# Attention, gated recurrence and spatial gating trunk with Strassen-Winograd products

A Trainium2 kernel in Tile, and a series of changes to it. Each change is traced through the code, then its result is given.

The kernel runs two residual blocks over 1024 tokens: normalised input, grouped attention and a gated recurrence with an output product, then a gated layer with group-wise spatial mixing and a second output product. The float32 operands of `mm3` are split into a high and a low part, and it sums three matmuls per product into PSUM. `winograd` forms each output product from seven block products over two halves of the contraction, in 14 turns; `operands(s + 1)` prepares a turn's splits before turn `s` issues its matmuls. Tiles come from pools with a fixed number of slots per tag, of which `big` (tag `m`, 16 slots) is the largest. PE is scheduled in code order throughout, and other engines are put in code order in the stretches marked by `tc.manual_schedule`; semaphores follow from tracked accesses.

## The inputs

The reference program's inputs, by name, type and shape:

~~~text
x: float32 [1, 1024, 1024]
norm_a: float32 [1, 1024]
w_in_a: float32 [1, 1024, 4352]
conv_w: float32 [1, 4, 1024]
conv_b: float32 [1, 1024]
gate_a_w: float32 [1, 8, 128, 128]
gate_a_b: float32 [1, 1024]
gate_x_w: float32 [1, 8, 128, 128]
gate_x_b: float32 [1, 1024]
lru_lambda: float32 [1, 1024]
q_norm_g: float32 [1, 64]
k_norm_g: float32 [1, 64]
sinks: float32 [1, 16]
w_out_a: float32 [1, 2048, 1024]
rel_bias: float32 [32, 16]
norm_c: float32 [1, 1024]
w_in_c: float32 [1, 1024, 6144]
ln_v_g: float32 [1, 2048]
ln_v_b: float32 [1, 2048]
spatial_w: float32 [1, 8, 128, 128]
spatial_b: float32 [1, 8, 128]
w_out_c: float32 [1, 2048, 1024]
~~~

## The kernel

This version passes the check below. Parts that the changes do not touch are left out, as marked.

~~~python
import math
from contextlib import ExitStack
import numpy as np
import concourse.bass as bass
import concourse.tile as tile
from concourse import mybir
from concourse.masks import make_identity
from concourse._compat import with_exitstack
F32 = mybir.dt.float32
F32R = mybir.dt.float32r
AF = mybir.ActivationFunctionType
ALU = mybir.AluOpType
AX = mybir.AxisListType
ET = mybir.EngineType
P = 128
S = 1024
D = 1024
NT = S // P
KT = D // P
HD = 64
NH = 16
NKV = 2
EPS = 1e-6
SPLIT_STEPS = {2: 7, 3: 8, 4: 9, 6: 10}
NEG = -1.0e30
C_ZA, C_GA, C_Q, C_K, C_V, C_GB = 0, 1024, 2048, 3072, 3200, 3328
W_IN_A = 4352
GW = 2048
NDIST = 383
R_CONV_W, R_CONV_B, R_GAB, R_GXB, R_LAM = 0, 32, 40, 48, 56
N_ROWS = 64
def bc(ap, pos, n):
    dims = [list(d) for d in ap.ap]
    dims.insert(pos, [0, n])
    return bass.AP(tensor=ap.tensor, offset=ap.offset, ap=dims)
def flip(ap):
    dims = [list(d) for d in ap.ap]
    step, n = dims[-1]
    dims[-1] = [-step, n]
    return bass.AP(tensor=ap.tensor, offset=ap.offset + step * (n - 1), ap=dims)
def rows_bc(ap, n):
    return bass.AP(tensor=ap.tensor, offset=ap.offset, ap=[[0, P], [1, n]])
@with_exitstack
def trunk_kernel(
    ctx, tc, x, norm_a, w_in_a, conv_w, conv_b, gate_a_w, gate_a_b, gate_x_w, gate_x_b,
    lru_lambda, q_norm_g, k_norm_g, sinks, w_out_a, rel_bias, norm_c, w_in_c, ln_v_g,
    ln_v_b, spatial_w, spatial_b, w_out_c, onehot, out,
):
    nc = tc.nc
    ctx.enter_context(tc.manual_schedule(engines={ET.PE}))
    w_in_a, w_out_a, w_in_c, w_out_c = w_in_a[0], w_out_a[0], w_in_c[0], w_out_c[0]
    x, out = x[0], out[0]
    const = ctx.enter_context(tc.tile_pool(name="const", bufs=1))
    big = ctx.enter_context(tc.tile_pool(name="big", bufs=16))
    wpool = ctx.enter_context(tc.tile_pool(name="wpool", bufs=5))
    rawpool = ctx.enter_context(tc.tile_pool(name="rawpool", bufs=2))
    ps = ctx.enter_context(tc.tile_pool(name="ps", bufs=8, space=bass.MemoryType.PSUM))
    dram = ctx.enter_context(tc.tile_pool(name="dram", bufs=1, space=bass.MemoryType.DRAM))
    def bank(name):
        return ps.tile([P, 512], F32, tag="p", name=name)
    def big_tile(dt, name):
        return big.tile([P, 2048], dt, tag="m", name=name)
    specs = []
    index = {}
    def add_spec(key, src):
        index[key] = len(specs)
        specs.append(src)
    def cols_k4(w, kh, c0):
        return w[kh * 512:(kh + 1) * 512, c0:c0 + 256].rearrange("(k p) c -> p k c", p=P)
    def cols_k8(w, c0):
        return w[:, c0:c0 + P].rearrange("(k p) c -> p k c", p=P)
    def cols_k2(w, r0, c0):
        return w[r0:r0 + 256, c0:c0 + 512].rearrange("(k p) c -> p k c", p=P)
# ... lines 74 to 89 left out
    def fetch_weights(i):
        for j in range(len(raws), min(i, last_spec[0]) + 1):
            raws[j] = rawpool.tile([P, specs[j].shape[1], specs[j].shape[2]], F32, tag="raw", name=f"raw{j}")
            nc.sync.dma_start(out=raws[j], in_=specs[j])
    def load_weights(i, prefetch=True):
        for j in range(len(wtiles), min(i, last_spec[0]) + 1):
            fetch_weights(j)
            hi = wpool.tile(list(raws[j].shape), F32R, tag="wh", name=f"wh{j}")
            lo = wpool.tile(list(raws[j].shape), F32R, tag="wl", name=f"wl{j}")
            nc.scalar.copy(out=hi, in_=raws[j])
            nc.vector.tensor_tensor(out=lo, in0=raws[j], in1=hi.bitcast(F32), op=ALU.subtract)
            wtiles.append((hi, lo))
            if prefetch:
                fetch_weights(j + 2)
    def weight(*key):
        i = index[key]
        load_weights(i + ahead[0])
        return wtiles[i]
    def mm3(acc, lh, ll, rh, rl, first, last, shared=False):
        nc.tensor.matmul(acc, lhsT=lh, rhs=rh, start=first, stop=False, skip_group_check=shared)
        nc.tensor.matmul(acc, lhsT=lh, rhs=rl, start=False, stop=False, skip_group_check=shared)
        nc.tensor.matmul(acc, lhsT=ll, rhs=rh, start=False, stop=last, skip_group_check=shared)
    ident = const.tile([P, P], F32, name="ident")
    make_identity(nc, ident)
    half_neg = const.tile([P, 8], F32, name="half_neg")
    nc.vector.memset(half_neg, -0.5)
    pair_ones = const.tile([P, 2], F32, name="pair_ones")
# ... lines 117 to 119 left out
    def power_rsqrt(dst, mean, width, name):
        m = small.tile([P, width], F32, tag="rsq", name=name)
        nc.vector.tensor_scalar(out=m, in0=mean[0], scalar1=mean[1], scalar2=EPS, op0=ALU.mult, op1=ALU.add)
        nc.gpsimd.tensor_tensor(out=dst, in0=m, in1=half_neg[:, :width], op=ALU.pow)
    small = ctx.enter_context(tc.tile_pool(name="small", bufs=4))
    def norm_square(xt, t, pool):
        xs = pool.tile([P, D], F32, tag="x4k", name=f"nxs{t}", bufs=3)
        ss = small.tile([P, 1], F32, tag="nss", name=f"nss{t}")
        nc.scalar.activation(out=xs, in_=xt, func=AF.Square, accum_out=ss)
        return xs, ss
    def norm_root(ss, t):
        rs = small.tile([P, 1], F32, tag="nrs", name=f"nrs{t}")
        power_rsqrt(rs, (ss, 1.0 / D), 1, f"nm{t}")
        return rs
    def norm_rs(xt, t, pool):
        xs, ss = norm_square(xt, t, pool)
        return xs, norm_root(ss, t)
    def norm_mul(xt, xs, rs, gain, parts=1):
        n = D // parts
        for i in range(parts):
            sl = slice(i * n, (i + 1) * n)
            nc.vector.scalar_tensor_tensor(out=xs[:, sl], in0=xt[:, sl], scalar=rs, in1=gain[:, sl],
                                           op0=ALU.mult, op1=ALU.mult)
    def h_tiles(tag):
        return [[[big_tile(F32R, f"{tag}{part}{i}{j}").rearrange("p (k s) -> p k s", k=4) for j in range(2)]
                 for i in range(2)] for part in "hl"]
    def h_at(hs, k, s0, n):
        return hs[k // 4][s0 // 512][:, k % 4, s0 % 512:s0 % 512 + n]
    def norm_transpose(xs, name, hh, hl, t):
        for i in range(2):
            pt = bank(f"pt{name}_{i}")
            for k in range(4):
                nc.tensor.transpose(pt[:, k * P:(k + 1) * P], xs[:, (4 * i + k) * P:(4 * i + k + 1) * P], ident)
            src = pt.rearrange("p (k s) -> p k s", k=4)
            c0 = (t % 4) * P
# ... lines 155 to 158 left out
    def proj_stationary_w(acc, key, hh, hl, s0, k0=0, k1=8):
        wh, wl = weight(*key)
        for k in range(k0, k1):
            mm3(acc, wh[:, k, :], wl[:, k, :], h_at(hh, k, s0, 512), h_at(hl, k, s0, 512),
                k == 0, k == 7)
    hh, hl = h_tiles("h")
    cols = const.tile([P, N_ROWS], F32, name="cols")
    sink_bc = const.tile([P, NH], F32, name="sink_bc")
    gk2 = const.tile([P, HD], F32, name="gk2")
    c_full = const.tile([P, 8], F32, name="c_full")
    c_half = const.tile([P, 8], F32, name="c_half")
    rdram = dram.tile([NH, 384], F32, name="rdram")
    x1dram = dram.tile([S, D], F32, name="x1dram")
    vdram = dram.tile([8, P, NT, 256], F32, name="vdram")
    ydram = dram.tile([8, P, 2, S], F32, name="ydram")
    p0 = ExitStack()
    pre = p0.enter_context(tc.tile_pool(name="pre", bufs=1, reuse_waits="tile"))
    xps = {}
    def load_x(t):
        if t % 2 == 0:
            xps[t // 2] = big_tile(F32, f"xp{t // 2}").rearrange("p (t c) -> p t c", t=2)
        xt = xps[t // 2][:, t % 2, :]
        nc.sync.dma_start(out=xt, in_=x[t * P:(t + 1) * P, :])
        return xt
# ... lines 183 to 185 left out
    gain_a = pre.tile([P, D], F32, name="gain_a")
# ... lines 187 to 189 left out
    gq_bc = pre.tile([P, HD], F32, name="gq_bc")
    gk_bc = pre.tile([P, HD], F32, name="gk_bc")
# ... lines 192 to 195 left out
    v_tiles = [big_tile(F32R, f"vt{i}")[:, :1536].rearrange("p (b h c) -> p b h c", b=4, h=NKV) for i in range(2)]
    def kv_pass(t, w_part, h_part, first, last):
        if first:
            kst[t] = bank(f"pk{t}")
# ... lines 200 to 206 left out
    def kv_raw(t):
        kraw = pre.tile([P, 256], F32, tag="kraw", name=f"kraw{t}", bufs=2)
# ... lines 209 to 212 left out
        sq = pre.tile([P, P], F32, tag="ksq", name=f"ksq{t}", bufs=2)
        nc.vector.tensor_tensor(out=sq, in0=kraw[:, :P], in1=kraw[:, :P], op=ALU.mult)
        ss = small.tile([P, 2], F32, tag="kss", name=f"kss{t}")
        nc.vector.tensor_reduce(out=ss, in_=sq.rearrange("p (h d) -> p h d", d=HD), axis=AX.X, op=ALU.add)
        rs = small.tile([P, 2], F32, tag="krs", name=f"krs{t}")
# ... lines 218 to 220 left out
    def k_norm(t):
        kraw, rs = kst[t]
        kn = pre.tile([P, 2, HD], F32, tag="kn", name=f"kn{t}", bufs=2)
# ... lines 224 to 226 left out
        ks_h = pre.tile([P, 2, 2, HD], F32R, tag="ks_h", name=f"ks_h{t}", bufs=2)
        ks_l = pre.tile([P, 2, 2, HD], F32R, tag="ks_l", name=f"ks_l{t}", bufs=2)
# ... lines 229 to 240 left out
    def col(r0, n):
        return cols[:, r0 + n:r0 + n + 1]
    rel_ext = pre.tile([33, NH], F32, name="rel_ext")
    oh = pre.tile([33, NDIST + 1], F32, name="oh")
    rows = pre.tile([N_ROWS, P], F32, name="rows")
    nc.vector.memset(rel_ext, NEG)
    def load_consts():
        nc.sync.dma_start(out=sink_bc, in_=rows_bc(sinks[0], NH))
        nc.sync.dma_start(out=rel_ext[0:32, :], in_=rel_bias)
        nc.sync.dma_start(out=oh, in_=onehot)
        for r0, src in ((R_CONV_B, conv_b), (R_GAB, gate_a_b), (R_GXB, gate_x_b), (R_LAM, lru_lambda)):
            nc.sync.dma_start(out=rows[r0:r0 + 8, :], in_=src[0].rearrange("(k p) -> k p", p=P))
        nc.sync.dma_start(out=rows[R_CONV_W:R_CONV_W + 32, :],
                          in_=conv_w[0].rearrange("w (k p) -> (w k) p", p=P))
    def tail_consts():
        pb = bank("pb")
        nc.tensor.matmul(pb[:NH, :NDIST + 1], lhsT=rel_ext, rhs=oh, start=True, stop=True)
        rsb = pre.tile([NH, NDIST + 1], F32, name="rsb")
# ... lines 259 to 265 left out
    def gb_step(c, f, half, khalf):
        if yb[c] is None:
            yb[c] = big_tile(F32, f"yb{c}").rearrange("p (f s) -> p f s", f=2)
        if khalf == 0:
            gb_acc[0] = bank(f"gb{c}_{f}_{half}")
        acc = gb_acc[0]
        proj_stationary_w(acc, ("gb", 2 * c + f), hh, hl, half * 512, khalf * 4, khalf * 4 + 4)
        return (yb[c][:, f, half * 512:(half + 1) * 512], acc) if khalf == 1 else None
    def gb_silu(c):
        nc.scalar.activation(out=yb[c], in_=yb[c], func=AF.Silu)
    def gb_part(c, f, half):
        for kh in range(2):
            evac = gb_step(c, f, half, kh)
        nc.scalar.copy(out=evac[0], in_=evac[1])
    def decay_consts():
        lam = cols[:, R_LAM:R_LAM + 8]
        sp = [const.tile([P, 8], F32, name=f"sp{i}") for i in range(5)]
# ... lines 283 to 300 left out
    def norm_next(t):
        if t < NT:
            xsr[t] = norm_rs(xts[t], t, pre)
    def mul_next(t):
        if t < NT:
            norm_mul(xts[t], *xsr[t], gain_a, parts=2 if t < 2 else 1)
    def transpose_next(t):
        if t < NT:
            norm_transpose(xsr[t][0], t, hh, hl, t)
# ... lines 310 to 357 left out
    at = p1.enter_context(tc.tile_pool(name="at", bufs=2, reuse_waits="tile"))
# ... lines 359 to 361 left out
    def bias_tile(hp):
        if hp not in bias_tiles:
            bt = at.tile([P, 2, 256], F32, tag="bias", name=f"bias{hp}")
            src = bass.AP(tensor=rdram.tensor, offset=rdram.offset + hp * 2 * 384,
                          ap=[[1, P], [384, 2], [1, 256]])
            nc.sync.dma_start(out=bt, in_=src)
            bias_tiles[hp] = bt
        return bias_tiles[hp]
    q_state = {}
    def q_step(hc, j):
        c, half = divmod(hc, 2)
        p, kh = divmod(j, 2)
        if kh == 0:
            q_state["acc"] = bank(f"pq{hc}_{p}")
        proj_stationary_w(q_state["acc"], ("q", c, p), hh, hl, half * 512, kh * 4, kh * 4 + 4)
        return kh == 1
    def q_parts(hc, p):
        acc = q_state["acc"]
        if p == 0:
            q_state[hc] = at.tile([P, 4, 4, P], F32R, tag="qs", name=f"qs{hc}"), []
        qs = q_state[hc][0]
        def block(p0):
            return flip(acc[p0:p0 + HD, :].rearrange("p (b s) -> p b s", b=4))
        sq = at.tile([P, 4, P], F32, tag="sq", name=f"sq{hc}_{p}", bufs=1)
# ... lines 386 to 392 left out
    def q_stats(hc, p, sq):
# ... lines 394 to 396 left out
        m = small.tile([P, 8], F32, tag="qm", name=f"qm{hc}_{p}", bufs=2)
        rs = small.tile([P, 8], F32, tag="qrs", name=f"qrs{hc}_{p}", bufs=5)
        rms = small.tile([P, 8], F32, tag="qrms", name=f"qrms{hc}_{p}", bufs=5)
# ... lines 400 to 403 left out
    def att_bias(u):
        c, b = units[u]
        k0 = 0 if b else P
        e = at.tile([P, 4, 256], F32, tag="e", name=f"e{u}")
# ... lines 408 to 417 left out
    def att_s(u):
# ... lines 419 to 425 left out
        mx = small.tile([P, 4], F32, tag="mx", name=f"mx{u}")
        nm = small.tile([P, 4], F32, tag="nm", name=f"nm{u}")
        sums = small.tile([P, 4], F32, tag="sums", name=f"sums{u}")
# ... lines 429 to 445 left out
        es = small.tile([P, 4], F32, tag="es", name=f"es{u}")
        nc.vector.tensor_tensor(out=es, in0=sink_bc[:, 4 * c:4 * c + 4], in1=nm, op=ALU.add)
        st["nm"], st["sums"], st["es"] = nm, sums, es
    def att_exp(u):
        st = state[u]
        e = st["e"][:, :, st["k0"]:256]
        for h in range(4):
            nc.scalar.activation(out=e[:, h], in_=e[:, h], func=AF.Exp,
                                 bias=st["nm"][:, h:h + 1], accum_out=st["sums"][:, h:h + 1])
        nc.scalar.activation(out=st["es"], in_=st["es"], func=AF.Exp)
    def att_scale(u):
        st = state[u]
        e = st["e"][:, :, st["k0"]:256]
        den = small.tile([P, 4], F32, tag="den", name=f"den{u}")
        nc.vector.tensor_tensor(out=den, in0=st["sums"], in1=st["es"], op=ALU.add)
        nc.vector.reciprocal(out=den, in_=den)
        for h in range(4):
            nc.vector.tensor_scalar(out=e[:, h], in0=e[:, h], scalar1=den[:, h:h + 1], scalar2=None, op0=ALU.mult)
    def att_pt(u):
# ... lines 465 to 467 left out
        for half in range(0 if b else 1, 2):
# ... lines 469 to 471 left out
            ph = at.tile([P, 2, 2, P], F32R, tag=f"ph{half}", name=f"ph{u}_{half}", bufs=1)
            pl = at.tile([P, 2, 2, P], F32R, tag=f"pl{half}", name=f"pl{u}_{half}", bufs=1)
# ... lines 474 to 477 left out
    def att_pv(u):
# ... lines 479 to 492 left out
        ot = at.tile([P, 256], F32, tag="ot", name=f"ot{u}")
# ... lines 494 to 496 left out
    def att_out(u):
        c, b = units[u]
        acc, ot = state[u]["acc"], state[u]["ot"]
        nc.vector.tensor_tensor(out=ot[0:HD, :], in0=acc[0:HD, 0:256], in1=ot[0:HD, :], op=ALU.add)
        nc.vector.tensor_tensor(out=ot[HD:P, :], in0=acc[HD:P, 256:512], in1=ot[HD:P, :], op=ALU.add)
        y = yb[c][:, :, b * P:(b + 1) * P]
        nc.gpsimd.tensor_tensor(out=y, in0=flip(ot.rearrange("p (j s) -> p j s", j=2)), in1=y, op=ALU.mult)
        state[u] = None
    za0 = [None]
    mix_acc = {}
    def mix_a_part(n, kind, half, khalf):
        if khalf == 0:
            mix_acc[n, kind, half] = bank(f"{kind}{n}_{half}")
        proj_stationary_w(mix_acc[n, kind, half], (kind, n), hh, hl, half * 512, khalf * 4, khalf * 4 + 4)
    def mix_a_product(n, kind):
        for half in range(2):
            for kh in range(2):
                mix_a_part(n, kind, half, kh)
    def mix_a_first(b):
        if b == 0:
            za0[0] = big_tile(F32, "za0").rearrange("p (i s) -> p i s", i=2)
        i, half, kh = b // 4, (b // 2) % 2, b % 2
        mix_a_part(0, ("za", "ga")[i], half, kh)
        return (za0[0][:, i, half * 512:(half + 1) * 512], mix_acc[0, ("za", "ga")[i], half]) if kh else None
    NU = len(units)
# ... lines 522 to 531 left out
    for t in range(NU + 2):
# ... lines 533 to 567 left out
        if t >= 2:
            att_out(t - 2)
    manual.__exit__(None, None, None)
    p1.close()
    def load_x1(src, tiles):
        for i in range(len(tiles), len(tiles) + 2):
            xt = big_tile(F32, "x1").rearrange("p (t c) -> p t c", t=2)
            nc.sync.dma_start(out=xt, in_=src[i * 256:(i + 1) * 256, :].rearrange("(t p) c -> p t c", p=P))
            tiles.append(xt)
    def split_a(hi, lo, src):
        hi, lo = [part.rearrange("p (k s) -> p k s", k=2) for part in (hi, lo)]
        nc.scalar.copy(out=hi, in_=src)
        nc.vector.tensor_tensor(out=lo, in0=src, in1=hi.bitcast(F32), op=ALU.subtract)
        return hi, lo
    def split_b(src, name):
        hi = wpool.tile([P, 2, 512], F32R, tag="wh", name=f"wh_{name}")
        lo = wpool.tile([P, 2, 512], F32R, tag="wl", name=f"wl_{name}")
        nc.scalar.copy(out=hi, in_=src)
        nc.vector.tensor_tensor(out=lo, in0=src, in1=hi.bitcast(F32), op=ALU.subtract)
        return hi, lo
    def load_quarter(alloc, w, r0, nh):
        ts = []
        for j in range(2):
            ts.append(alloc(j))
            nc.sync.dma_start(out=ts[j], in_=cols_k2(w, r0 + 256 * j, nh * 512))
        return ts
    def raw_quarter(w, r0, nh, name):
        return load_quarter(lambda j: rawpool.tile([P, 2, 512], F32, tag="raw", name=f"{name}{j}"), w, r0, nh)
    def winograd(acc_tiles, pool_of, w, parts, b11, first_a, done, after, finish):
        sub, add = ALU.subtract, ALU.add
        plan = [(0, False, (0, 0)), (1, False, (0, 0)), (1, False, (1, 1)), (0, True, (0, 1)), (1, True, (0, 1)),
                (0, True, (1, 1)), (0, True, (1, 0))]
        turns = [(i, n) for i in range(3) for n in range(2)] + [(i, n) for n in range(2) for i in (3, 4)] + \
            [(i, n) for i in (5, 6) for n in range(2)]
        needs = [[], ["b21"], ["b12"], ["b22"], [], ["b11"], ["b21"]]
        t = [b11[0], None]
        b = {}
        xs = {}
        loaded = [0]
        def load_b(s):
            while loaded[0] <= min(s, len(turns) - 1):
                i, n = turns[loaded[0]]
                for name in needs[i]:
                    kh, nh = int(name[1]) - 1, int(name[2]) - 1
                    b[n, name] = load_quarter(
                        lambda j: pool_of().tile([P, 2, 512], F32, tag="braw", name=f"{name}_{i}{n}_{j}", bufs=4),
                        w, parts[n][0] + kh * 512, nh)
                if (i, n) == (1, 0):
                    t[1] = load_quarter(lambda j: pool_of().tile([P, 2, 512], F32, tag="t1", name=f"b11_{j}", bufs=2),
                                        w, parts[1][0], 0)
                loaded[0] += 1
        def combine(eng, dst, p, q, op):
            for j in range(2):
                eng.tensor_tensor(out=dst[j], in0=p[j], in1=q[j], op=op)
        def quarter(n, kh, h):
            return [parts[n][1](2 * kh + j)[:, :, h * 512:(h + 1) * 512] for j in range(2)]
        def sums_a(n, i):
            a11, a21, a12, a22 = [quarter(n, kh, h) for kh in range(2) for h in range(2)]
            if i == 1:
                xs[n] = [pool_of().tile([P, 2, 512], F32, tag="x4k", name=f"sa{n}_{j}", bufs=3) for j in range(2)]
                combine(nc.vector, xs[n], a21, a22, add)
            elif i == 2:
                combine(nc.vector, a21, a11, a21, sub)
                combine(nc.vector, a11, xs[n], a11, sub)
            else:
                combine(nc.vector, a12, a12, a11, sub)
        early = {1: [(0, 1)], 2: [(0, 2)], 3: [(1, 1)], 4: [(1, 2)], 5: [(0, 4)], 7: [(1, 4)]}
        def sources(i, n):
            if i == 0:
                return quarter(n, 0, 0), b11[n], None
            if i == 1:
                return quarter(n, 1, 0), b[n, "b21"], None
            if i == 2:
                return xs[n], t[n], (b[n, "b12"], t[n])
            if i == 3:
                return quarter(n, 0, 0), t[n], (b[n, "b22"], t[n])
            if i == 4:
                return quarter(n, 1, 0), b[n, "b22"], None
            if i == 5:
                return quarter(n, 0, 1), b[n, "b11"], (t[n], b[n, "b11"])
            return quarter(n, 1, 1), t[n], (b[n, "b21"], t[n])
        def operands(s):
            load_b(s + 1)
            src_a, src_b, of = sources(*turns[s])
            pa, pb = [], []
            for j in range(2):
                if of:
                    nc.vector.tensor_tensor(out=src_b[j], in0=of[0][j], in1=of[1][j], op=sub)
                if s == 0 and j == 0:
                    pa.append(first_a)
                else:
                    parts_tile = big_tile(F32R, f"wa{s}_{j}")
                    pa.append(split_a(parts_tile[:, :1024], parts_tile[:, 1024:], src_a[j]))
                pb.append(split_b(src_b[j], f"w{s}_{j}"))
            return pa, pb
        sets = {}
        manual = tc.manual_schedule(engines={ET.Activation, ET.DVE, ET.Pool, ET.SP})
        manual.__enter__()
        ops = operands(0)
        count = len(turns)
        for s, (i, n) in enumerate(turns):
            nxt = operands(s + 1) if s + 1 < count else None
            for args in early.get(s, []):
                sums_a(*args)
            pa, pb = ops
            bank_set, adds, (ih, nh) = plan[i]
            if not adds and n == 0:
                sets[bank_set] = [bank(f"m{s}_{m}") for m in range(4)]
            accs = sets[bank_set]
            order = [(j, m) for m in range(4) for j in range(2)] if s == count - 1 else \
                [(j, m) for j in range(2) for m in range(4)]
            for j, m in order:
                for k in range(2):
                    sl = slice(m * P, (m + 1) * P)
                    mm3(accs[m], pa[j][0][:, k, sl], pa[j][1][:, k, sl], pb[j][0][:, k, :], pb[j][1][:, k, :],
                        not adds and n == 0 and j == 0 and k == 0, n == 1 and j == 1 and k == 1, shared=True)
                if j == 1 and n == 1:
                    tok = 4 * ih + m
                    dst = acc_tiles[tok // 2][:, tok % 2, nh * 512:(nh + 1) * 512]
                    nc.vector.tensor_tensor(out=dst, in0=accs[m], in1=dst, op=add)
                    if i in (1, 4, 5, 6):
                        done(tok, nh, dst)
                after(s, j, m)
            ops = nxt
        finish()
        manual.__exit__(None, None, None)
    ahead[0] = 4
    ya = [None] * 4
    p3 = ExitStack()
    ma = p3.enter_context(tc.tile_pool(name="ma", bufs=1, reuse_waits="tile"))
    def mix_a_conv(n):
        if n == 0:
            z = za0[0][:, 0, :]
        else:
            z = ma.tile([P, S], F32, tag="z", name=f"z{n}")
            for h in range(2):
                nc.scalar.copy(out=z[:, h * 512:(h + 1) * 512], in_=mix_acc[n, "za", h])
        xa = ma.tile([P, S], F32, tag="xa", name=f"xa{n}", bufs=2)
        nc.scalar.activation(out=xa, in_=z, func=AF.Identity, scale=col(R_CONV_W + 24, n), bias=col(R_CONV_B, n))
        for d in range(1, 4):
            nc.vector.scalar_tensor_tensor(out=xa[:, d:], in0=z[:, :S - d], scalar=col(R_CONV_W + 8 * (3 - d), n),
                                           in1=xa[:, d:], op0=ALU.mult, op1=ALU.add)
        return xa
    def mix_a_split(n, xa):
        xh = ma.tile([P, S], F32R, tag="xh", name=f"xh{n}")
        xl = ma.tile([P, S], F32R, tag="xl", name=f"xl{n}")
        nc.scalar.copy(out=xh, in_=xa)
        nc.vector.tensor_tensor(out=xl, in0=xa, in1=xh.bitcast(F32), op=ALU.subtract)
        return xa, xh, xl
    def mix_a_silu(n):
        sg = ma.tile([P, S], F32, tag="sg", name=f"sg{n}")
# ... lines 719 to 727 left out
    def mix_a_gates(n, xa, xh, xl):
        gr = ma.tile([P, 2, P], F32, tag="gr", name=f"gr{n}")
        nc.sync.dma_start(out=gr[:, 0, :], in_=gate_a_w[0, n])
        nc.sync.dma_start(out=gr[:, 1, :], in_=gate_x_w[0, n])
        gh = ma.tile([P, 2, P], F32R, tag="gh", name=f"gh{n}")
        gl = ma.tile([P, 2, P], F32R, tag="gl", name=f"gl{n}")
        nc.scalar.copy(out=gh, in_=gr)
        nc.vector.tensor_tensor(out=gl, in0=gr, in1=gh.bitcast(F32), op=ALU.subtract)
        r = ma.tile([P, S], F32, tag="r", name=f"r{n}", bufs=2)
        it = ma.tile([P, S], F32, tag="it", name=f"it{n}")
# ... lines 738 to 744 left out
    def mix_a_scan(n, r, it, xa):
        em = ma.tile([P, S], F32, tag="sg", name=f"em{n}")
# ... lines 747 to 756 left out
    def mix_a_out(y, r):
        nc.gpsimd.tensor_tensor(out=y, in0=y, in1=r, op=ALU.mult)
# ... lines 759 to 794 left out
    first = split_a(ma.tile([P, S], F32R, tag="xh", name="first_a0"), ma.tile([P, S], F32R, tag="xl", name="first_a1"),
# ... lines 796 to 800 left out
    late = {"po": p4.enter_context(tc.tile_pool(name="po", bufs=1, reuse_waits="tile"))}
    h1h, h1l = [[None] * 2 for _ in range(2)], [[None] * 2 for _ in range(2)]
    st_all = const.tile([P, NT, 8, 6], F32, name="st_all")
    def v_stats(t, g, src):
        for i in range(2):
            nc.vector.bn_stats(out=st_all[:, t, g + i, :], in_=src[:, i * 256:(i + 1) * 256])
    def v_tile(t):
# ... lines 808 to 812 left out
        vst = late["vp"].tile([P, 1024], F32, tag="vst", name=f"vst{t}", bufs=4)[:, :512]
# ... lines 814 to 817 left out
    def x1_row(t):
        return x1[t // 2][:, t % 2, :]
    def norm_c_transpose(t):
        for hs, part in ((h1h, "h"), (h1l, "l")):
            for i in range(2):
                if hs[i][t // 4] is None:
                    hs[i][t // 4] = big_tile(F32R, f"g{part}{i}{t // 4}").rearrange("p (k s) -> p k s", k=4)
        norm_transpose(x1_row(t), f"c{t}", h1h, h1l, t)
    def x1_done(t, nh, dst):
        if nh == 1 - t // 4:
            xt = x1_row(t)
            nc.sync.dma_start(out=x1dram[t * P:(t + 1) * P, :], in_=xt)
            ss = norm_square(xt, f"c{t}", late["po"])[1]
            rs = []
            norms.append([0, lambda: rs.append(norm_root(ss, f"c{t}")),
                          lambda: norm_mul(xt, xt, rs[0], late["gain_c"])])
    norms = []
    def norms_step(least):
        for one in norms:
            one[0] += 1
            if one[0] > least and len(one) > 1:
                one.pop(1)()
    def out_a_after(s, j, m):
        norms_step(1)
        if s == 0 and j == 0 and m == 0:
            load_x1(x, x1)
        if s == 7 and (j, m) == (0, 0):
            late["gain_c"] = late["po"].tile([P, D], F32, tag="gain_c", name="gain_c")
            nc.sync.dma_start(out=late["gain_c"], in_=rows_bc(norm_c[0], D))
        if s == 12 and j == 1 and m in (1, 3):
            norm_c_transpose(m // 2)
        if s == 13 and j == 1 and m in (0, 1):
            norm_c_transpose(2 + m)
    b11_tile = big_tile(F32, "b11a").rearrange("p (j k s) -> p j k s", j=2, k=2)
    b11 = b11, load_quarter(lambda j: b11_tile[:, j], w_out_a, 0, 0)
    x1 = []
    load_x1(x, x1)
    winograd(x1, lambda: late["po"], w_out_a, [(1024, yb.__getitem__), (0, ya.__getitem__)], b11, first, x1_done,
             out_a_after, lambda: [norms_step(0) for _ in range(2)])
    last_spec[0] = len(specs) - 1
    p4.close()
    p5 = ExitStack()
    late["vp"] = p5.enter_context(tc.tile_pool(name="vp", bufs=1, reuse_waits="tile"))
    for t in range(4):
        v_tile(t)
        norm_c_transpose(4 + t)
    (b11, b12), (b21, b22) = [[(h1h[i][j], h1l[i][j]) for j in range(2)] for i in range(2)]
    tsum = [[big_tile(F32R, f"t{i}{part}").rearrange("p (k s) -> p k s", k=4) for part in "hl"] for i in range(4)]
    whole = {}
    def token_sum(i):
        if i % 2 == 0:
            tiles = [late["vp"].tile([P, 1024], F32, tag=("vst" if i else f"vsum{j}"), name=f"t{i}w{j}",
                                     bufs=4 if i else 1) for j in range(2)]
            whole[i] = [tiles[k // 2][:, k % 2 * 512:(k % 2 + 1) * 512] for k in range(4)]
        elif i == 1:
            whole[1] = whole[3] = [late["vp"].tile([P, 512], F32, tag="sum", name=f"t1w{k}", bufs=4) for k in range(4)]
        p, q = ((b12, b11), (b22, 0), (b22, b12), (b21, 1))[i]
        for k in range(4):
            eng = nc.vector if k < 3 else nc.gpsimd
            dst = whole[i][k]
            ph, pl = [part[:, k, :].bitcast(F32) for part in p]
            if i % 2 == 0:
                qh, ql = [part[:, k, :].bitcast(F32) for part in q]
                eng.tensor_tensor(out=dst, in0=ph, in1=qh, op=ALU.subtract)
                eng.tensor_tensor(out=dst, in0=dst, in1=pl, op=ALU.add)
                eng.tensor_tensor(out=dst, in0=dst, in1=ql, op=ALU.subtract)
            else:
                eng.tensor_tensor(out=dst, in0=pl, in1=whole[q][k], op=ALU.subtract)
                eng.tensor_tensor(out=dst, in0=dst, in1=ph, op=ALU.add)
    def token_sum_split(i):
        for k in range(4):
            hi, lo = [part[:, k, :] for part in tsum[i]]
            nc.scalar.copy(out=hi, in_=whole[i][k])
            nc.vector.tensor_tensor(out=lo, in0=whole[i][k], in1=hi.bitcast(F32), op=ALU.subtract)
    def v_operands(vc):
        raw = []
        for d in range(2):
            for kh in range(2):
                pool, tag = (late["vp"], f"raw{kh}") if d else (rawpool, "raw")
                raw.append(pool.tile([P, 4, 256], F32, tag=tag, name=f"rawv{vc}_{d}{kh}"))
# ... lines 898 to 900 left out
        def make(i):
            if i == 2:
                sums.extend(late["vp"].tile([P, 4, 256], F32, tag=f"vsum{j}", name=f"vs{vc}_{j}") for j in range(2))
# ... lines 904 to 910 left out
            hi = wpool.tile([P, 4, 256], F32R, tag="wh", name=f"whv{vc}_{i}")
            lo = wpool.tile([P, 4, 256], F32R, tag="wl", name=f"wlv{vc}_{i}")
# ... lines 913 to 926 left out
    def run(steps):
        for f, *args in steps:
            f(*args)
    def v_chunk(vc, ops, steps):
        sets = [[bank(f"v{vc}_{j}_{i}") for i in range(2)] for j in range(3)]
        vs = [late["vp"].tile([P, 1024], F32, tag="vst", name=f"vst{vc}_{j}", bufs=4) for j in range(4)]
        for i, (j, adds, bop) in enumerate(plan):
            (ah, al), (bh, bl) = ops[i], bops[bop]
            for m in range(4):
                acc = sets[j][m // 2][:, (m % 2) * 256:(m % 2 + 1) * 256]
                for k in range(4):
                    tok = slice(m * P, (m + 1) * P)
                    mm3(acc, bh[:, k, tok], bl[:, k, tok], ah[:, k, :], al[:, k, :], not adds and k == 0 and m % 2 == 0, k == 3,
                        shared=True)
            first = i in (0, 2, 3)
            q = {0: 0, 1: 0, 2: 1, 3: 3, 4: 3, 5: 1, 6: 2}[i]
            for h in range(2):
                dst = vs[q][:, h * 512:(h + 1) * 512]
                if first or i == 6:
                    nc.scalar.copy(out=dst, in_=sets[j][h])
                else:
                    nc.vector.tensor_tensor(out=dst, in0=sets[j][h], in1=dst, op=ALU.add)
            if not first:
                d, th = divmod(q, 2)
                v = vs[q].rearrange("p (t c) -> p t c", t=4)
                for m in range(4):
                    nc.vector.bn_stats(out=st_all[:, 4 * th + m, 2 * vc + d, :], in_=v[:, m, :])
                nc.sync.dma_start(out=vdram[2 * vc + d, :, 4 * th:4 * th + 4, :], in_=v)
            run(steps.get(i, []))
    def group_operands(kind, g):
        c0 = (2 * GW if kind == "g" else 0) + g * 256
        raw = []
        for kh in range(2):
            raw.append(rawpool.tile([P, 4, 256], F32, tag="raw", name=f"raw{kind}{g}_{kh}"))
            nc.sync.dma_start(out=raw[kh], in_=w_in_c[kh * 512:(kh + 1) * 512, c0:c0 + 256].rearrange("(k p) c -> p k c", p=P))
        (a11, a12), (a21, a22) = [[raw[kh][:, :, d * P:(d + 1) * P] for kh in range(2)] for d in range(2)]
        sums = []
        ops = []
        def add_up(i):
            sums.append(late["vp"].tile([P, 4, P], F32, tag="sum", name=f"s{i}{kind}{g}", bufs=4))
            p, q, op = ((a21, a22, ALU.add), (sums[0], a11, ALU.subtract), (a11, a21, ALU.subtract),
                        (a12, sums[1 % len(sums)], ALU.subtract))[i]
            nc.gpsimd.tensor_tensor(out=sums[i], in0=p, in1=q, op=op)
        def split(i):
            srcs = (a11, a12) if i == 0 else (a22,) if i == 3 else (sums[1], sums[0]) if i == 1 else sums[2:]
            hi = wpool.tile([P, 2, 4, P], F32R, tag="wh", name=f"wh{kind}{g}_{i}")
            lo = wpool.tile([P, 2, 4, P], F32R, tag="wl", name=f"wl{kind}{g}_{i}")
            for j, src in enumerate(srcs):
                nc.scalar.copy(out=hi[:, j], in_=src)
                nc.vector.tensor_tensor(out=lo[:, j], in0=src, in1=hi[:, j].bitcast(F32), op=ALU.subtract)
                ops.append((hi[:, j], lo[:, j]))
        steps = {0: [(add_up, 0), (add_up, 1)], 1: [(split, 0), (add_up, 2)], 2: [(add_up, 3)], 3: [(split, 1)],
                 5: [(split, 2)], 6: [(split, 3)]}
        return ops, steps
    manual = tc.manual_schedule(engines={ET.Activation, ET.DVE, ET.Pool, ET.SP})
    manual.__enter__()
    order = [(kind, g) for g in range(8) for kind in "gu"]
    ops, make = v_operands(1)
    for i in range(5):
        make(i)
    for vc in range(1, 4):
        steps = {0: [(make, 5)], 1: [(make, 6)]}
        v_chunk_steps = {}
        def load_next():
            if vc < 3:
                v_chunk_steps["next"] = v_operands(vc + 1)
            else:
                following.extend(group_operands(*order[0]))
                for i, part in {0: 2, 1: 2, 2: 3, 3: 3, 5: 5, 6: 6}.items():
                    steps.setdefault(part, []).extend(following[1].get(i, []))
        def make_next(i):
            v_chunk_steps["next"][1](i)
        following = []
        steps[1].append((load_next,))
        if vc < 3:
            for i in range(5):
# ... lines 1003 to 1015 left out
    gp = late["vp"] = p5.enter_context(tc.tile_pool(name="gp", bufs=1, reuse_waits="tile"))
    mv = const.tile([P, NT, 2], F32, name="mv")
    rstd = const.tile([P, NT], F32, name="rstd")
# ... lines 1019 to 1021 left out
    def group_prep(g):
        v = big_tile(F32, f"vg{g}").rearrange("p (t c) -> p t c", t=NT)
        nc.sync.dma_start(out=v, in_=vdram[g])
        lng = gp.tile([P, 256], F32, tag="lng", name=f"lng{g}")
        lnb = gp.tile([P, 256], F32, tag="lnb", name=f"lnb{g}")
        sb = gp.tile([P, P], F32, tag="sb", name=f"sb{g}", bufs=2)
# ... lines 1028 to 1030 left out
        ws = gp.tile([P, P], F32, tag="ws", name=f"ws{g}")
        nc.sync.dma_start(out=ws, in_=spatial_w[0, g])
        return v, lng, lnb, sb, ws
    def group_mask(ws):
        nc.gpsimd.affine_select(out=ws, in_=ws, pattern=[[-1, P]], compare_op=ALU.is_ge, fill=0.0, base=0,
                                channel_multiplier=1)
    def group_ws(g, ws):
        pt = bank(f"pw{g}")
        nc.tensor.transpose(pt[:, :P], ws, ident)
        w2 = gp.tile([P, 2, P], F32R, tag="w2", name=f"w2{g}")
        nc.scalar.copy(out=w2[:, 0, :], in_=pt[:, :P])
        nc.vector.tensor_tensor(out=w2[:, 1, :], in0=pt[:, :P], in1=w2[:, 0, :].bitcast(F32), op=ALU.subtract)
        return w2.rearrange("p r t -> p (r t)")
    def group_norm(t, v, lng, lnb, vh, vl, eng):
# ... lines 1045 to 1050 left out
        for i in [t - 1] * (t > 0) + [t] * (t == NT - 1):
            eng.tensor_tensor(out=vl[:, i, :], in0=v[:, i, :], in1=vh[:, i, :].bitcast(F32), op=ALU.subtract)
    def group_product(kind, g, ops, done, steps):
        accs = [bank(f"{kind}{g}_{i}") for i in range(3)]
        for i, (j, adds, bop) in enumerate(plan):
            acc = accs[j]
            (ah, al), (bh, bl) = ops[i], bops[bop]
            for k in range(4):
                mm3(acc, ah[:, k, :], al[:, k, :], bh[:, k, :], bl[:, k, :], not adds and k == 0, k == 3, shared=True)
            done(i, acc)
            run(steps.get(i, []))
    def group_gate(g, ops, steps):
        sg = big_tile(F32, f"sg{g}").rearrange("p (d h s) -> p d h s", d=2, h=2)
        c11, c12, c21, c22 = [sg[:, d, h, :] for d in range(2) for h in range(2)]
        def done(i, acc):
            if i in (0, 2, 3):
                nc.scalar.copy(out={0: c11, 2: c12, 3: c22}[i], in_=acc)
            elif i == 6:
                nc.scalar.activation(out=c21, in_=acc, func=AF.Silu)
            else:
                c = {1: c11, 4: c22, 5: c12}[i]
                nc.vector.tensor_tensor(out=c, in0=acc, in1=c, op=ALU.add)
                nc.scalar.activation(out=c, in_=c, func=AF.Silu)
        group_product("g", g, ops, done, steps)
        return sg
    def group_u(g, ops, sg, steps):
        us = [gp.tile([P, 512], F32, tag="ug", name=f"ug{g}_{i}", bufs=4) for i in range(4)]
        c11, c12, c21, c22 = us
        gates = [sg[:, d, h, :] for d in range(2) for h in range(2)]
        def done(i, acc):
            if i in (0, 2, 3):
                nc.scalar.copy(out={0: c11, 2: c12, 3: c22}[i], in_=acc)
            elif i == 6:
                nc.vector.tensor_tensor(out=c21, in0=acc, in1=gates[2], op=ALU.mult)
            else:
                j = {1: 0, 4: 3, 5: 1}[i]
                nc.vector.tensor_tensor(out=us[j], in0=acc, in1=us[j], op=ALU.add)
                nc.gpsimd.tensor_tensor(out=us[j], in0=us[j], in1=gates[j], op=ALU.mult)
        group_product("u", g, ops, done, steps)
        return us
    def group_spatial(g, d, half, ug, vhl, w2, sb):
        vh, vl = vhl
        y = gp.tile([P, 4, P], F32, tag="yt", name=f"yt{g}_{d}_{half}", bufs=2)
# ... lines 1094 to 1110 left out
    def load_y(g):
        yg[g] = big_tile(F32, f"yg{g}").rearrange("p (f s) -> p f s", f=2)
        nc.sync.dma_start(out=yg[g], in_=ydram[g])
    spatial = []
    for n, (kind, g) in enumerate(order):
# ... lines 1116 to 1124 left out
        else:
            vh = gp.tile([P, NT, 256], F32R, tag="vh", name=f"vh{g}")
            vl = gp.tile([P, NT, 256], F32R, tag="vl", name=f"vl{g}")
            for i in range(8):
                steps.setdefault(i // 2 if g == 7 else min(i, 6), []).append(
                    (group_norm, i, v, lng, lnb, vh, vl, nc.gpsimd if g == 7 else nc.vector))
            us = group_u(g, ops, sg, steps)
            spatial = [(g, d, half, us[2 * d + half], (vh, vl), w2[0], sb)
                       for d, half in ((0, 0), (0, 1), (1, 1), (1, 0))]
        ops = nxt
        following = group_operands(*order[n + 2]) if n + 2 < len(order) else (None, {})
    load_y(0)
    for args in spatial:
        group_spatial(*args)
    manual.__exit__(None, None, None)
    b11 = raw_quarter(w_out_c, 0, 0, "rawc")
    load_y(1)
    first_tile = big_tile(F32R, "first_c")
    first = split_a(first_tile[:, :1024], first_tile[:, 1024:], yg[0][:, :, 0:512])
    b11_tile = big_tile(F32, "b11c").rearrange("p (j k s) -> p j k s", j=2, k=2)
    b11 = b11, load_quarter(lambda j: b11_tile[:, j], w_out_c, 1024, 0)
    for g in (4, 5):
        load_y(g)
    p5.close()
    sp = ctx.enter_context(tc.tile_pool(name="sp", bufs=1, reuse_waits="tile"))
    for g in (2, 3):
        load_y(g)
    x2 = []
    load_x1(x1dram, x2)
    def store(t, n, dst):
        nc.sync.dma_start(out=out[t * P:(t + 1) * P, n * 512:(n + 1) * 512], in_=dst)
    def out_c_after(s, j, m):
        if s < 2 and j == 0 and m == 0:
            load_y(6 + s)
        if s == 2 and j == 0 and m == 0:
            load_x1(x1dram, x2)
    winograd(x2, lambda: sp, w_out_c, [(0, yg.__getitem__), (1024, lambda g: yg[4 + g])], b11, first, store, out_c_after,
             lambda: None)
def distance_onehot():
    max_exact, buckets, max_dist, window = 16, 32, 128, 128
    oh = np.zeros((33, NDIST + 1), np.float32)
    for i in range(NDIST + 1):
        dist = 255 - i
        if 0 <= dist < window:
            if dist < max_exact:
                b = dist
            else:
                b = min(max_exact + int(math.log(dist / max_exact) / math.log(max_dist / max_exact)
                                        * (buckets - max_exact)), buckets - 1)
        else:
            b = buckets
        oh[b, i] = 1.0
    return oh
_INS = ['x', 'norm_a', 'w_in_a', 'conv_w', 'conv_b', 'gate_a_w', 'gate_a_b', 'gate_x_w', 'gate_x_b',
        'lru_lambda', 'q_norm_g', 'k_norm_g', 'sinks', 'w_out_a', 'rel_bias', 'norm_c', 'w_in_c', 'ln_v_g',
        'ln_v_b', 'spatial_w', 'spatial_b', 'w_out_c']
_OUTS = [((1, 1024, 1024), 'float32')]
def kernel(**inputs):
# ... lines 1183 to 1187 left out
    nc = _bacc.Bacc("TRN2", target_bir_lowering=False, num_devices=1, dynamic_dma_scratch_size=1024)
    arrays, args = {}, []
    given = {name: _np.ascontiguousarray(inputs[name]) for name in _INS}
    given["onehot"] = distance_onehot()
    for name, a in given.items():
        arrays[f"in_{name}_dram"] = a
        args.append(nc.dram_tensor(f"in_{name}_dram", a.shape, _mybir.dt.from_np(a.dtype), kind="ExternalInput").ap())
    for i, (shape, dtype) in enumerate(_OUTS):
        dt = _mybir.dt.from_np(_np.dtype(dtype))
        args.append(nc.dram_tensor(f"out_{i}_dram", shape, dt, kind="ExternalOutput").ap())
# ... lines 1198 to 1203 left out
~~~

## The check

Each version is built for the chip and then run in the instruction-level simulator with its race detector on. The run must end, and the outputs must be finite and agree with the reference within bounds. A version can fail by a data race (a PSUM bank conflict among them), a semaphore race, a deadlock, NaN or inf, wrong values, a read of memory that it has not written, or a refusal by the build. The simulator fills memory that was never written with NaN and refuses most reads of bytes that still belong to an earlier tile. Tile gives a tile its slot at its first write; tiles of one tag take their slots in the order in which the code first writes them, while other ready work may be reordered; a deadlock over slots is found when the kernel is built.

## Change 1, to the kernel above

~~~diff
--- before.py
+++ after.py
@@ -634,25 +634,27 @@
         early = {1: [(0, 1)], 2: [(0, 2)], 3: [(1, 1)], 4: [(1, 2)], 5: [(0, 4)], 7: [(1, 4)]}
         def sources(i, n):
             if i == 0:
-                return quarter(n, 0, 0), b11[n], None
+                return quarter(n, 0, 0), b11[n]
             if i == 1:
-                return quarter(n, 1, 0), b[n, "b21"], None
+                return quarter(n, 1, 0), b[n, "b21"]
             if i == 2:
-                return xs[n], t[n], (b[n, "b12"], t[n])
+                combine(nc.vector, t[n], b[n, "b12"], t[n], sub)
+                return xs[n], t[n]
             if i == 3:
-                return quarter(n, 0, 0), t[n], (b[n, "b22"], t[n])
+                combine(nc.vector, t[n], b[n, "b22"], t[n], sub)
+                return quarter(n, 0, 0), t[n]
             if i == 4:
-                return quarter(n, 1, 0), b[n, "b22"], None
+                return quarter(n, 1, 0), b[n, "b22"]
             if i == 5:
-                return quarter(n, 0, 1), b[n, "b11"], (t[n], b[n, "b11"])
-            return quarter(n, 1, 1), t[n], (b[n, "b21"], t[n])
+                combine(nc.vector, b[n, "b11"], t[n], b[n, "b11"], sub)
+                return quarter(n, 0, 1), b[n, "b11"]
+            combine(nc.vector, t[n], b[n, "b21"], t[n], sub)
+            return quarter(n, 1, 1), t[n]
         def operands(s):
             load_b(s + 1)
-            src_a, src_b, of = sources(*turns[s])
+            src_a, src_b = sources(*turns[s])
             pa, pb = [], []
             for j in range(2):
-                if of:
-                    nc.vector.tensor_tensor(out=src_b[j], in0=of[0][j], in1=of[1][j], op=sub)
                 if s == 0 and j == 0:
                     pa.append(first_a)
                 else:
@@ -661,7 +663,7 @@
                 pb.append(split_b(src_b[j], f"w{s}_{j}"))
             return pa, pb
         sets = {}
-        manual = tc.manual_schedule(engines={ET.Activation, ET.DVE, ET.Pool, ET.SP})
+        manual = tc.manual_schedule(engines={ET.Pool, ET.SP})
         manual.__enter__()
         ops = operands(0)
         count = len(turns)
~~~

The change moves the in-place B subtractions from the per-half loop of `operands` into `sources`, via `combine`, and removes Activation and DVE from the engines that `winograd` schedules manually. Two things are to be checked: whether each `combine` call keeps the destination and operand order of the subtraction it replaces, and whether slots of `wh`, `wl`, `m`, `braw` and `x4k` can always be released without circular waiting.

`combine` issues `eng.tensor_tensor(out=dst[j], in0=p[j], in1=q[j], op=op)` for `j` 0 and 1. For `i == 2` the removed line had `t[n]` as output, `b12` first and `t[n]` second; the call passes the same three. For 3 and 6 the first operand is `b22` and `b21`, with `t[n]` as second operand and output. For 5 both forms write `b11` as `t[n]` minus `b11`. `sources` returns before either `split_b`, so each split reads a finished difference.

In code order two turns' splits hold four of five `wh` and `wl` slots. Eight A tiles, four accumulators and four `wa` tiles fill at most 16 of `m`; `b11_tile` is last read in `operands(1)`, and the tiles that `norm_c_transpose` takes from turn 12 on follow the last reads of all A tiles. `load_b(s + 1)` adds at most two `braw` tiles to at most two that `operands(s)` has yet to read. `sums_a(1, 1)` follows `operands(4)`, the last read of `xs[0]`, in `x4k`. The four `p` banks of turn 4 follow turn 3's reads of the set that they replace.

Every slot wait therefore points at earlier code. PE, SP, Pool and each tag's first writes keep code order, so the earliest unfinished instruction can always run.

Verdict: it passes the check.

Result: the version passed the check.

## Change 2, on top of change 1

~~~diff
--- before.py
+++ after.py
@@ -122,18 +122,13 @@
         nc.vector.tensor_scalar(out=m, in0=mean[0], scalar1=mean[1], scalar2=EPS, op0=ALU.mult, op1=ALU.add)
         nc.gpsimd.tensor_tensor(out=dst, in0=m, in1=half_neg[:, :width], op=ALU.pow)
     small = ctx.enter_context(tc.tile_pool(name="small", bufs=4))
-    def norm_square(xt, t, pool):
+    def norm_rs(xt, t, pool):
         xs = pool.tile([P, D], F32, tag="x4k", name=f"nxs{t}", bufs=3)
         ss = small.tile([P, 1], F32, tag="nss", name=f"nss{t}")
         nc.scalar.activation(out=xs, in_=xt, func=AF.Square, accum_out=ss)
-        return xs, ss
-    def norm_root(ss, t):
         rs = small.tile([P, 1], F32, tag="nrs", name=f"nrs{t}")
         power_rsqrt(rs, (ss, 1.0 / D), 1, f"nm{t}")
-        return rs
-    def norm_rs(xt, t, pool):
-        xs, ss = norm_square(xt, t, pool)
-        return xs, norm_root(ss, t)
+        return xs, rs
     def norm_mul(xt, xs, rs, gain, parts=1):
         n = D // parts
         for i in range(parts):
@@ -593,7 +588,7 @@
         return ts
     def raw_quarter(w, r0, nh, name):
         return load_quarter(lambda j: rawpool.tile([P, 2, 512], F32, tag="raw", name=f"{name}{j}"), w, r0, nh)
-    def winograd(acc_tiles, pool_of, w, parts, b11, first_a, done, after, finish):
+    def winograd(acc_tiles, pool_of, w, parts, b11, first_a, done, after):
         sub, add = ALU.subtract, ALU.add
         plan = [(0, False, (0, 0)), (1, False, (0, 0)), (1, False, (1, 1)), (0, True, (0, 1)), (1, True, (0, 1)),
                 (0, True, (1, 1)), (0, True, (1, 0))]
@@ -625,12 +620,12 @@
             a11, a21, a12, a22 = [quarter(n, kh, h) for kh in range(2) for h in range(2)]
             if i == 1:
                 xs[n] = [pool_of().tile([P, 2, 512], F32, tag="x4k", name=f"sa{n}_{j}", bufs=3) for j in range(2)]
-                combine(nc.vector, xs[n], a21, a22, add)
+                combine(nc.gpsimd, xs[n], a21, a22, add)
             elif i == 2:
-                combine(nc.vector, a21, a11, a21, sub)
-                combine(nc.vector, a11, xs[n], a11, sub)
+                combine(nc.gpsimd, a21, a11, a21, sub)
+                combine(nc.gpsimd, a11, xs[n], a11, sub)
             else:
-                combine(nc.vector, a12, a12, a11, sub)
+                combine(nc.gpsimd, a12, a12, a11, sub)
         early = {1: [(0, 1)], 2: [(0, 2)], 3: [(1, 1)], 4: [(1, 2)], 5: [(0, 4)], 7: [(1, 4)]}
         def sources(i, n):
             if i == 0:
@@ -668,9 +663,9 @@
         ops = operands(0)
         count = len(turns)
         for s, (i, n) in enumerate(turns):
-            nxt = operands(s + 1) if s + 1 < count else None
             for args in early.get(s, []):
                 sums_a(*args)
+            nxt = operands(s + 1) if s + 1 < count else None
             pa, pb = ops
             bank_set, adds, (ih, nh) = plan[i]
             if not adds and n == 0:
@@ -691,7 +686,6 @@
                         done(tok, nh, dst)
                 after(s, j, m)
             ops = nxt
-        finish()
         manual.__exit__(None, None, None)
     ahead[0] = 4
     ya = [None] * 4
@@ -829,18 +823,9 @@
         if nh == 1 - t // 4:
             xt = x1_row(t)
             nc.sync.dma_start(out=x1dram[t * P:(t + 1) * P, :], in_=xt)
-            ss = norm_square(xt, f"c{t}", late["po"])[1]
-            rs = []
-            norms.append([0, lambda: rs.append(norm_root(ss, f"c{t}")),
-                          lambda: norm_mul(xt, xt, rs[0], late["gain_c"])])
-    norms = []
-    def norms_step(least):
-        for one in norms:
-            one[0] += 1
-            if one[0] > least and len(one) > 1:
-                one.pop(1)()
+            _, rs = norm_rs(xt, f"c{t}", late["po"])
+            norm_mul(xt, xt, rs, late["gain_c"])
     def out_a_after(s, j, m):
-        norms_step(1)
         if s == 0 and j == 0 and m == 0:
             load_x1(x, x1)
         if s == 7 and (j, m) == (0, 0):
@@ -855,7 +840,7 @@
     x1 = []
     load_x1(x, x1)
     winograd(x1, lambda: late["po"], w_out_a, [(1024, yb.__getitem__), (0, ya.__getitem__)], b11, first, x1_done,
-             out_a_after, lambda: [norms_step(0) for _ in range(2)])
+             out_a_after)
     last_spec[0] = len(specs) - 1
     p4.close()
     p5 = ExitStack()
@@ -968,7 +953,7 @@
             sums.append(late["vp"].tile([P, 4, P], F32, tag="sum", name=f"s{i}{kind}{g}", bufs=4))
             p, q, op = ((a21, a22, ALU.add), (sums[0], a11, ALU.subtract), (a11, a21, ALU.subtract),
                         (a12, sums[1 % len(sums)], ALU.subtract))[i]
-            nc.gpsimd.tensor_tensor(out=sums[i], in0=p, in1=q, op=op)
+            nc.vector.tensor_tensor(out=sums[i], in0=p, in1=q, op=op)
         def split(i):
             srcs = (a11, a12) if i == 0 else (a22,) if i == 3 else (sums[1], sums[0]) if i == 1 else sums[2:]
             hi = wpool.tile([P, 2, 4, P], F32R, tag="wh", name=f"wh{kind}{g}_{i}")
@@ -1160,8 +1145,7 @@
             load_y(6 + s)
         if s == 2 and j == 0 and m == 0:
             load_x1(x1dram, x2)
-    winograd(x2, lambda: sp, w_out_c, [(0, yg.__getitem__), (1024, lambda g: yg[4 + g])], b11, first, store, out_c_after,
-             lambda: None)
+    winograd(x2, lambda: sp, w_out_c, [(0, yg.__getitem__), (1024, lambda g: yg[4 + g])], b11, first, store, out_c_after)
 def distance_onehot():
     max_exact, buckets, max_dist, window = 16, 32, 128, 128
     oh = np.zeros((33, NDIST + 1), np.float32)
~~~

The change moves the `sums_a` combines to Pool and ahead of `operands(s + 1)`, runs each norm whole inside `x1_done` without `finish`, and moves `add_up` to DVE. Two things are to be checked: whether `xs[1]` can get its `x4k` slots while `xs[0]` still has a reader in a later `operands` call, and whether every `x1_row` is stored, then normalised, before `norm_c_transpose` reads it.

`sums_a(1, 1)` stands on Pool at turn 3, before `operands(4)`. `x4k` has three slots; both `xs[0]` tiles and `xs[1][0]` fill them, so Pool waits at `xs[1][1]`. Pool's own reads of `xs[0]`, in `sums_a(0, 2)`, come earlier in its order. What remains is `split_a` in `operands(4)`, a `nc.scalar.copy` and a `nc.vector.tensor_tensor`. The waiting combine is on Pool, not on Activation or DVE, so they pass the stalled Pool. Their target `wa4_0` takes an `m` slot freed by turn 2's matmuls, which need nothing from `xs[1]`. An `xs[0]` tile is released and Pool proceeds. The A quarters allow the earlier place: `sums_a(n, 2)` still follows `operands(0)` and `operands(1)`, which read the original `a11`, and `sums_a(n, 4)` follows `operands(2)` and `operands(3)`, which read the original `a12`.

`x1_done` acts on tokens 0 to 3 at turn 9 and on 4 to 7 at turn 13, when each row's last half is added. `gain_c` is loaded at turn 7. Inside the call the store reads `xt` before `norm_mul` overwrites it, and tracked accesses keep that order. `norm_c_transpose` takes rows 0 and 1 at turn 12, 2 and 3 at turn 13, and 4 to 7 after `winograd`, each behind its `norm_mul`. On DVE `add_up` reads `raw` tiles and earlier sums, and the `split` calls of the group before, which release its `sum` slots, come earlier in code.

Verdict: it passes the check.

Result: the version passed the check.

## Change 3, to the kernel above

~~~diff
--- before.py
+++ after.py
@@ -666,9 +666,9 @@
         ops = operands(0)
         count = len(turns)
         for s, (i, n) in enumerate(turns):
-            nxt = operands(s + 1) if s + 1 < count else None
             for args in early.get(s, []):
                 sums_a(*args)
+            nxt = operands(s + 1) if s + 1 < count else None
             pa, pb = ops
             bank_set, adds, (ih, nh) = plan[i]
             if not adds and n == 0:
@@ -689,7 +689,6 @@
                         done(tok, nh, dst)
                 after(s, j, m)
             ops = nxt
-        finish()
         manual.__exit__(None, None, None)
     ahead[0] = 4
     ya = [None] * 4
~~~

The change places the `sums_a` calls of each `winograd` turn before `operands(s + 1)` and removes the call to `finish()` at the end. Two things are to be checked: whether every entry in `norms` has run its `norm_root` and `norm_mul` before `norm_c_transpose` reads its row, and whether `xs[1]` can get its `x4k` slots given where the last reads of `xs[0]` stand in DVE order.

An entry in `norms` is a count and two closures. `norms_step(1)` raises the count in the pair that appended it, pops `norm_root` at the next pair and `norm_mul` at the one after. In turn 13 token 7 is appended at `(1, 3)`, the last pair, so its count only reaches 1. The two `norms_step(0)` calls sat in `finish`, which is no longer called. `norm_c_transpose(7)` would then read a row that is written but not normalised. That gives wrong values, which only a run can show.

The build stops before any run. At turn 3 `sums_a(1, 1)` now precedes `operands(4)`. `x4k` has `bufs=3`: the two `xs[0]` tiles and `xs[1][0]` take all three, and the combine that writes `xs[1][1]` waits on DVE.

A tile of `xs[0]` is released only after `split_a` in `operands(4)` has read it, and the `lo` subtraction there is a `nc.vector.tensor_tensor` behind that combine. DVE is manual, so it cannot pass. `xs[1][0]` also has only later readers. DVE waits for a slot that its own later instruction frees.

Verdict: it deadlocks.

Result: the version deadlocked.

~~~text
DeadlockException: Deadlock detected!
Tile raw34_6700 (needed by I-6701, InstDMACopy from kernel.py::93) is waiting for a slot of tag 'raw' of pool 'rawpool' (bufs=2); all of that tag's slots are held by rawa0_5498, rawa1_5500.
Tile b22_30_0_5893 (needed by I-5894, InstDMACopy from kernel.py::592) is waiting for a slot of tag 'braw' of pool 'po' (bufs=4); all of that tag's slots are held by b12_20_0_5743, b12_20_1_5745, b12_21_0_5817, b12_21_1_5819.
Tile sa1_1_5814 (needed by I-5816, InstTensorTensor from kernel.py::621) is waiting for a slot of tag 'x4k' of pool 'po' (bufs=3); all of that tag's slots are held by sa0_0_5665, sa0_1_5666, sa1_0_5813.
If the tiles on a line above must be live at the same time, raise bufs= for their tag or give some of them another tag.
[cut]
~~~

## Change 4, to the kernel above

~~~diff
--- before.py
+++ after.py
@@ -667,7 +667,7 @@
         count = len(turns)
         for s, (i, n) in enumerate(turns):
             nxt = operands(s + 1) if s + 1 < count else None
-            for args in early.get(s, []):
+            for args in early.get(s + 1, []):
                 sums_a(*args)
             pa, pb = ops
             bank_set, adds, (ih, nh) = plan[i]
~~~

The change looks up `early` with `s + 1` instead of `s`, so each `sums_a` call is issued one `winograd` turn sooner, still after that turn's `operands` call. Two things are to be checked: whether every `operands` call that needs an original A quarter precedes the `sums_a` that overwrites it, and whether the `x4k` slots that `xs[1]` needs are released by reads of `xs[0]` earlier in DVE order.

`sums_a(0, 2)` overwrites `a21` and `a11` of `n` 0 and now stands at turn 1, after `operands(2)`. The original `a11` is read by `operands(0)`; `a21` is first taken by `i == 5`, which wants the changed one. For `n` 1 the overwrite stands at turn 3, after `operands(1)`. `sums_a(n, 4)` changes `a12` at turns 4 and 6; `i == 1` takes the original `a12`, in `operands(2)` and `operands(3)`, and `i == 4` the changed one, in `operands(7)` and `operands(9)`. The A quarters hold.

`sums_a(1, 1)` now stands at turn 2, after `operands(3)`. It asks for two `x4k` tiles of a tag with `bufs=3`. The two `xs[0]` tiles are live, because `operands(4)` reads them and is issued only at turn 3. `xs[1][0]` takes the third slot, and the combine that writes `xs[1][1]` needs a fourth.

The read that would release `xs[0]` includes the `lo` subtraction in `split_a`, on DVE. DVE is manual, so it stands behind the waiting combine. The readers of `xs[1][0]` are later still. The combine waits for a slot, the slot for the subtraction, and the subtraction for the combine: the build finds a deadlock.

Verdict: it deadlocks.

Result: the version deadlocked.

~~~text
DeadlockException: Deadlock detected!
Tile raw34_6705 (needed by I-6706, InstDMACopy from kernel.py::93) is waiting for a slot of tag 'raw' of pool 'rawpool' (bufs=2); all of that tag's slots are held by rawa0_5498, rawa1_5500.
Tile b22_30_0_5893 (needed by I-5894, InstDMACopy from kernel.py::592) is waiting for a slot of tag 'braw' of pool 'po' (bufs=4); all of that tag's slots are held by b12_20_0_5743, b12_20_1_5745, b12_21_0_5817, b12_21_1_5819.
Tile sa1_1_5762 (needed by I-5764, InstTensorTensor from kernel.py::621) is waiting for a slot of tag 'x4k' of pool 'po' (bufs=3); all of that tag's slots are held by sa0_0_5609, sa0_1_5610, sa1_0_5761.
If the tiles on a line above must be live at the same time, raise bufs= for their tag or give some of them another tag.
[cut]
~~~
